# A change to a kernel

A Trainium2 kernel in Tile for eight cores. Each change is traced through the code before it is run; then its result is given, and at the end why.

## The inputs

From the reference program:

~~~python
D_MODEL = 1024
BATCH = 1
SEQ = 512
DEPTH = 2
GRID_W = 64
CTX_LEN = 256
N_MIXERS = 2
N_CONV_LAYERS = (DEPTH + 1) // 2
N_NA_LAYERS = DEPTH // 2
CONV_WIDTH = 31
NA_HEADS = 16
NA_HEAD_DIM = D_MODEL // NA_HEADS
NA_KH = 8
NA_KW = 16
NA_KB_W = 2 * NA_KW
NA_NCB = GRID_W // NA_KW
D_FF = ((8 * D_MODEL // 3 + 127) // 128) * 128
FFN_CONV_WIDTH = 3
N_MOD = 6
RMS_EPS = 1e-6
LN_EPS = 1e-5
NEG_INF = -1e30
kernel_name = 'hybrid_conv_natten_dit_block'
_drawn_inputs = setup_float32
def setup_float32(seed: int = 0) -> dict:
    key = jax.random.key(0)
    ks = iter(jax.random.split(key, 32))
    D, F = D_MODEL, D_FF
    def nrm(shape, s):
        return jax.random.normal(next(ks), shape, jnp.float32) * s
    def gain(shape):
        return 1.0 + nrm(shape, 0.05)
    return {
        'x': nrm((BATCH, SEQ, D), 1.0),
        'c': nrm((BATCH, D), 1.0),
        'ctx': nrm((BATCH, CTX_LEN, D), 1.0),
        'c_ctx': nrm((D,), 1.0),
        'mod_w': nrm((DEPTH, D, N_MOD * D), 0.5 * D ** -0.5),
        'mod_b': nrm((DEPTH, N_MOD * D), 0.02),
        'mix_pre_g': gain((DEPTH, D)),
        'mix_post_g': gain((DEPTH, D)),
        'ffn_pre_g': gain((DEPTH, D)),
        'ffn_post_g': gain((DEPTH, D)),
        'cv_w_pw1': nrm((N_CONV_LAYERS, D, 2 * D), D ** -0.5),
        'cv_b_pw1': nrm((N_CONV_LAYERS, 2 * D), 0.02),
        'cv_w_dw': nrm((N_CONV_LAYERS, CONV_WIDTH, D), CONV_WIDTH ** -0.5),
        'cv_b_dw': nrm((N_CONV_LAYERS, D), 0.02),
        'cv_ln_g': gain((N_CONV_LAYERS, D)),
        'cv_ln_b': nrm((N_CONV_LAYERS, D), 0.02),
        'cv_w_pw2': nrm((N_CONV_LAYERS, D, D), D ** -0.5),
        'cv_b_pw2': nrm((N_CONV_LAYERS, D), 0.02),
        'na_w_qkv': nrm((N_NA_LAYERS, D, 3 * D), D ** -0.5),
        'na_w_o': nrm((N_NA_LAYERS, D, D), D ** -0.5),
        'na_rpb': nrm((N_NA_LAYERS, NA_HEADS, 2 * NA_KH - 1, 2 * NA_KW - 1), 0.5),
        'ffn_w_up': nrm((DEPTH, D, 2 * F), D ** -0.5),
        'ffn_w_dw': nrm((DEPTH, FFN_CONV_WIDTH, F), FFN_CONV_WIDTH ** -0.5),
        'ffn_b_dw': nrm((DEPTH, F), 0.02),
        'ffn_w_down': nrm((DEPTH, F, D), F ** -0.5),
    }
def setup_float32(seed=0):
    import zlib
    import numpy as np
    out = dict(_drawn_inputs(seed))
    spreads = {}
    factors = {'mix_pre_g': 2.71,
     'mix_post_g': 2.726,
     'ffn_post_g': 2.815,
     'cv_b_pw1': 8.0,
     'cv_b_dw': 3.941,
     'cv_ln_g': 2.868,
     'cv_ln_b': 7.479,
     'cv_b_pw2': 4.441,
     'ffn_b_dw': 7.896}
    for name, (base, spread) in spreads.items():
        noise = np.random.default_rng([zlib.crc32(name.encode()), seed]).standard_normal(out[name].shape)
        drawn = base * np.exp(spread * noise) if base else spread * noise
        out[name] = jnp.asarray(drawn.astype(out[name].dtype))
    for name, factor in factors.items():
        out[name] = (out[name] * factor).astype(out[name].dtype)
    return out
def setup_inputs():
    return {k: jnp.asarray(v).astype(jnp.bfloat16) for k, v in setup_float32(0).items()}
~~~

## The kernel

This version passes the check below. Lines that stand in the diff are not repeated here, as marked.

~~~python
import numpy as np
import ml_dtypes
from concourse import mybir
from concourse.masks import make_identity
import concourse.bass as bass
BF = mybir.dt.bfloat16
F32 = mybir.dt.float32
A = mybir.AluOpType
AF = mybir.ActivationFunctionType
AX = mybir.AxisListType
G8 = [list(range(8))]
ALL = ("core_a", "core_b", "hbm")
KT = 8
def input_shard_spec():
    return {
        "x": (None, ALL, None),
        "ctx": (None, ALL, None),
        "cv_w_dw": (None, None, ALL),
        "cv_b_dw": (None, ALL),
        "ffn_w_dw": (None, None, ALL),
        "ffn_b_dw": (None, ALL),
        "ffn_w_down": (None, ALL, None),
        "na_rpb": (None, ALL, None, None),
    }
class St:
    def __init__(self, name, n, cond):
        self.name, self.n, self.N, self.c = name, n, 8 * n, cond
def kernel(tc, ins, outs):
    nc = tc.nc
    out = outs[0]
    ins = {k: v[:] for k, v in ins.items()}
    V, S, PE, GP, SP = nc.vector, nc.scalar, nc.tensor, nc.gpsimd, nc.sync
    lat, ctx = St("l", 64, 0), St("c", 32, 1)
    streams = (lat, ctx)
    anti_np = np.ascontiguousarray(np.eye(128, dtype=ml_dtypes.bfloat16)[::-1])
    mask = np.zeros((128, 3, 8, 32), np.float32)
    for v, (q0, ks) in enumerate([(0, 0), (16, 8), (48, 32)]):
        for p in range(128):
            qc = q0 + 15 - (p % 16)
            c0 = min(max(qc - 8, 0), 48)
            for j in range(32):
                if not (c0 <= ks + j < c0 + 16):
                    mask[p, v, :, j] = -1e30
    consts_np = np.concatenate([anti_np, mask.reshape(128, 768).astype(ml_dtypes.bfloat16)], axis=1)
    consts_d = nc.inline_tensor(consts_np, name="consts_tab")
    with (
        tc.sbuf_pool(name="sb", bufs=1) as sb,
        tc.psum_pool(name="mm", bufs=5) as pmm,
# ... lines 49 to 54 stand in the diff
        def W(name, shape, dt=BF, tag=None, bufs=1):
            return wk.tile(shape, dt, name=name, tag=tag or name, bufs=bufs)
        def mm_ps(dt=F32):
            return pmm.tile([128, 512], dt, name="mmps", tag="mm")
        def sm_ps(dt=F32):
            return psm.tile([128, 512 if dt == F32 else 1024], dt, name="smps", tag="sm")
        pid = SP.partition_id()
        identt = T("identt", [128, 128])
        make_identity(nc, identt[:])
        ident = identt[:]
        mod_w = ins["mod_w"]
        w1d = ins["cv_w_pw1"][0]
        def kp(ap):
# ... lines 68 to 76 stand in the diff
        xt = T("xt", [96, 1024])
        SP.dma_start(xt[0:64], ins["x"][0])
# ... lines 79 to 101 stand in the diff
            return r.unsqueeze(1).to_broadcast([128, 8, n])
        def mean_sq(st, sq):
            ps = sm_ps()
            for k in range(KT):
                PE.matmul(ps[:, 0:st.n], lhsT=ones[:], rhs=sq[:, k], start=(k == 0), stop=(k == KT - 1))
# ... lines 107 to 120 stand in the diff
            shared[name] = t
            return t
        m0a = D("m0a", [128, 8, 2 * 2], F32)
        m0b = D("m0b", [128, 8, 4 * 2], F32)
        m1 = D("m1", [128, 8, 6 * 2], F32)
        for st in streams:
            st.xg = D("xg" + st.name, [128, 8, 8 * st.n])
            st.vg = D("vg" + st.name, [128, 8, st.n])
            st.ag = [[D(f"ag{l}{st.name}{h}", [128, 8, 4 * st.n]) for h in range(2)] for l in range(2)]
            st.nch = 4 if st is lat else 2
            st.rs = [[D(f"rs0{st.name}{i}", [128, 8, 8 // st.nch * st.n]) for i in range(st.nch)]]
        lat.ag.append([D(f"ag2l{h}", [128, 8, 256]) for h in range(2)])
        lat.rs.append([D(f"rs1l{i}", [128, 8, 128]) for i in range(4)])
        og = D("og", [128, 8, 64])
        fin = D("fin", [128, 8, 512])
        with tc.collective(replica_groups=G8, shared_outs=[t[:] for t in shared.values()], sems=len(shared)) as cc:
            sems = dict(zip(shared, cc.sems))
            def allgather(name, src):
                d = shared[name]
                inc = cc.remote_dma_broadcast_einops(d[:], src, remote_sem=sems[name], repeat="R p f -> S p R f")
                cc.wait_inc(sems[name], inc, acquire=[d[:]])
            def alltoall(name, src):
                d = shared[name]
                inc = cc.remote_dma_broadcast_einops(d[:], src, remote_sem=sems[name], rearrange="R p S f -> S p R f")
# ... lines 145 to 159 stand in the diff
            xv = xT_ps[:, 0:768].rearrange("p (k t) -> p k t", k=8)
            lat.x = T("xl", [128, 8, 64], F32)
            ctx.x = T("xc", [128, 8, 32], F32)
            V.tensor_copy(lat.x[:], xv[:, :, 0:64])
            V.tensor_copy(ctx.x[:], xv[:, :, 64:96])
            v2T_ps = sm_ps(BF)
            PE.transpose(v2T_ps[:, 0:44], v2[:], ident[0:44, 0:44])
            v2T = T("v2T", [128, 44], F32)
            V.tensor_copy(v2T[:], v2T_ps[:, 0:44])
            def mods(w, ntile, mb, dst):
                ps = sm_ps()
                for j in range(ntile):
                    for k in range(KT):
                        PE.matmul(ps[:, 2 * j:2 * j + 2], lhsT=w[:, k, j * 128:(j + 1) * 128], rhs=cs[:, k],
                                  start=(k == 0), stop=(k == KT - 1))
                mo = T("mo" + dst, [128, ntile, 2], F32)
                V.tensor_tensor(mo[:], ps[:, 0:2 * ntile].rearrange("p (j c) -> p j c", c=2),
                                mb.unsqueeze(2).to_broadcast([128, ntile, 2]), op=A.add)
# ... lines 178 to 188 stand in the diff
            for t in range(31):
                V.tensor_scalar(dg[:, t], ident, v2T[:, 12 + t:13 + t], None, op0=A.mult)
            def mcol(m, i, c):
                return m[:].rearrange("p r (j c) -> p (r j) c", c=2)[:, 8 * i:8 * i + 8, c]
            sh1 = T("sh1", [128, 8, 2])
            V.tensor_copy(sh1[:], m0a[:].rearrange("p r (j c) -> p (r j) c", c=2)[:, 0:8])
            b1 = T("b1", [128, 2, 2], F32)
            ps = sm_ps()
            for h in range(2):
                for k in range(KT):
                    PE.matmul(ps[:, 2 * h:2 * h + 2], lhsT=w1[:, k, h * 128:(h + 1) * 128], rhs=sh1[:, k],
                              start=(k == 0), stop=(k == KT - 1))
            V.tensor_tensor(b1[:], ps[:, 0:4].rearrange("p (h c) -> p h c", c=2),
                            v2T[:, 2:4].unsqueeze(2).to_broadcast([128, 2, 2]), op=A.add)
            for st in streams:
                st.g1 = T("g1" + st.name, [128, 8], F32)
                V.scalar_tensor_tensor(st.g1[:], mcol(m0a, 1, st.c), 1.0, v2T[:, 4:12], op0=A.add, op1=A.mult)
                st.w1 = T("w1" + st.name, [128, 8, 256])
                for k in range(KT):
                    V.tensor_scalar(st.w1[:, k], w1[:, k], st.g1[:, k:k + 1], None, op0=A.mult)
            for st in streams:
                N, n = st.N, st.n
                pa, pg = mm_ps(), mm_ps()
                for h, p in ((1, pg), (0, pa)):
                    for k in range(KT):
                        st.first = PE.matmul(p[:, 0:N], lhsT=st.w1[:, k, h * 128:(h + 1) * 128],
                                  rhs=st.xg[:].rearrange("p r (k t) -> p r k t", k=8)[:, :, k],
                                  start=(k == 0), stop=(k == KT - 1))
                sg = W("sg" + st.name, [128, N], BF)
                S.activation(sg[:], pg[:, 0:N], AF.Sigmoid, bias=b1[:, 1, st.c:st.c + 1], scale=1.0)
                st.u = T("u" + st.name, [128, N + 30])
# ... lines 220 to 245 stand in the diff
                for t in range(31):
                    PE.matmul(pc[:, 0:N], lhsT=dg[:, t], rhs=st.u[:, t:t + N], start=(t == 0), stop=(t == 30))
                st.v = T("v" + st.name, [128, 8, n])
# ... lines 249 to 283 stand in the diff
            rp = T("rp", [30, 64])
            V.memset(rp[:], 0.0)
            SP.dma_start(rp[:, 16:47], ins["na_rpb"][0].rearrange("h a b -> (h a) b"))
            rscr = drp.tile([2, 15, 64], BF, name="rscr")
            SP.dma_start(rscr[:].rearrange("h a b -> (h a) b"), rp[:])
            wide = T("wide", [128, 2, 8, 48])
            base = rscr[:]
            for h in range(2):
                for r in range(8):
# ... lines 293 to 303 stand in the diff
                    V.scalar_tensor_tensor(t[:], mcol(m, i, st.c), 1.0, vec(gi, l), op0=A.add, op1=A.mult)
# ... lines 305 to 325 stand in the diff
                    st.sent = V.tensor_tensor(a[:, kk], t[:, kk], sh[:, kk].unsqueeze(2).to_broadcast([128, 4, n]), op=A.add)
                    allgather(name + str(h), a[:, kk].rearrange("p k t -> p (k t)"))
            def kview(agt):
                vs = [a[:].rearrange("p r (k t) -> p r k t", k=4) for a in agt]
                return [vs[k // 4][:, :, k % 4] for k in range(KT)]
            def ffn(st, l, agt, rst):
# ... lines 332 to 361 stand in the diff
                    for mi in range(cpm):
                        m = c * cpm + mi
                        pd = mm_ps()
                        for j, (h, w) in enumerate(hs):
                            PE.matmul(pd[:, 0:N], lhsT=wdn[l][0:w, j, m * 128:(m + 1) * 128], rhs=h[0:w], start=(j == 0), stop=(j == 2))
                        pdv = pd[:, 0:N].rearrange("p (r t) -> p r t", r=8)
                        if mi % 2:
                            V.tensor_copy(snd[:, :, mi], pdv)
                        else:
                            S.activation(snd[:, :, mi], pdv, AF.Copy)
                    alltoall(rst[c], snd[:].rearrange("p r m t -> p r (m t)"))
# ... lines 373 to 383 stand in the diff
                st.gpost2 = coef(0, 3, "gpo2", st, m0b, 3, False)
                st.sh2 = mcol(m0b, 1, st.c)
# ... lines 386 to 392 stand in the diff
                ms_ps = mean_sq(st, sq)
                m2 = W("m2" + st.name, [128, n], F32)
                V.tensor_tensor(m2[:], mu[:], mu[:], op=A.mult)
                V.tensor_tensor(m2[:], ms_ps, m2[:], op=A.subtract)
# ... lines 397 to 432 stand in the diff
            sh2 = mcol(m1, 3, 0)
            al = kview(lat.ag[1])
            ac_ = kview(ctx.ag[1])
            att = T("att", [128, 4096], tag="xgl")
            qz = att[:, 0:1024].rearrange("p (h f) -> p h f", h=2)
            V.memset(qz[64:128, 0], 0.0)
            V.memset(qz[0:64, 1], 0.0)
            kT_ = att[:, 1024:1536]
            kc = att[:, 1536:1792]
            vl = att[:, 2048:3072].rearrange("p (a b) -> p a b", a=8)
            vc = att[:, 1792:2048].rearrange("p (a b) -> p a b", a=2)
            def proj(o, src, N):
                p = mm_ps()
                for k in range(KT):
                    PE.matmul(p[:, 0:N], lhsT=wqkv[:, k, o * 128:(o + 1) * 128], rhs=src[k], start=(k == 0), stop=(k == KT - 1))
                return p
            def blk(ap):
                return ap.rearrange("p (r b c) -> p b r c", b=4, c=16)
            p = proj(0, al, 512)
            V.tensor_scalar(qz[0:64, 0].rearrange("p (b r c) -> p b r c", b=4, r=8), blk(p[0:64]), 0.125, None, op0=A.mult)
# ... lines 453 to 459 stand in the diff
            for n4 in range(4):
                src = pv[:, :, kst[n4]:kst[n4] + 32]
                if n4 % 2:
# ... lines 463 to 522 stand in the diff
            V.tensor_copy(xb[:], lat.x[:])
            xo_ps = sm_ps(BF)
            for k in range(KT):
                hp = slice(64 * (k // 4), 64 * (k // 4) + 64)
                PE.transpose(xo_ps[hp, (k % 4) * 128:(k % 4 + 1) * 128], xb[:, k], ident)
            xo = T("xo", [128, 512])
            V.tensor_copy(xo[:], xo_ps[:, 0:512])
            allgather("fin", xo[:])
            ov = out[0].rearrange("(r t) (h d) -> h t r d", r=8, h=2)
            for h in range(2):
                SP.dma_start(ov[h], fin[64 * h:64 * h + 64])
~~~

## The check

Each version is built for the chip and then run in the instruction-level simulator with its race detector on. The run must end, and the outputs must be finite and agree with the reference within bounds. A version can fail by a data race, a semaphore race, a deadlock, NaN or inf, wrong values, a read of memory that it has not written, or a refusal by the build. The simulator fills memory that was never written with NaN and refuses most reads of bytes that still belong to an earlier tile. Tile gives a tile its slot at its first write; tiles of one tag take their slots in the order in which the code first writes them, while other ready work may be reordered; a deadlock over slots is found when the kernel is built. The race detector takes semaphore waits and drains, with what follows from them, as order. Queue order serves between TensorE's matmuls and transposes, except in the row-tile case below; on another engine it does not order a compute instruction's write after an earlier compute instruction's read, whatever the distance. It also counts as data races, when nothing orders them, two engines on one PSUM bank and 32-partition quadrant, reads included; two matmuls from different row tiles of one tiling mode into one bank and quadrant; and two Pool instructions in which different Q7 cores both read or both write the same 16 partitions, the cores being counted from each operand's start partition. A wait on an engine's compute instruction covers its earlier compute instructions. Most reads of SBUF or PSUM bytes last written under another tensor's name are refused, padding included.

## Change 1, to the kernel above

~~~diff
--- before.py
+++ after.py
@@ -49,6 +49,7 @@
         tc.psum_pool(name="sm", bufs=3) as psm,
         tc.tile_pool(name="dr", bufs=1, space=bass.MemoryType.DRAM) as drp,
         tc.sbuf_pool(name="wk", bufs=1) as wk,
+        tc.manual_schedule(engines={mybir.EngineType.SP}),
     ):
         def T(name, shape, dt=BF, tag=None):
             return sb.tile(shape, dt, name=name, tag=tag or name)
@@ -68,9 +69,18 @@
             return ap.rearrange("(k p) c -> p k c", p=128)
         def krow(ap):
             return ap.rearrange("(k p) -> k p", p=128)
+        SYNC = mybir.DependencyInfo(mybir.DependencyClass.Sync, mybir.DependencyReason.DATA)
+        chain = []
         def gate(d, on):
-            tc.add_manual_dep(d.ins, on.ins.name, mybir.DependencyInfo(mybir.DependencyClass.Sync, mybir.DependencyReason.DATA),
-                              reason="load order")
+            tc.add_manual_dep(d.ins, on.ins.name, SYNC, reason="load order")
+        def load(dst, src, on=None):
+            d = SP.dma_start(dst, src)
+            if on is not None:
+                gate(d, on)
+            if len(chain) >= 3:
+                gate(d, chain[-3])
+            chain.append(d)
+            return d
         crow = T("crow", [16, 128])
         SP.dma_start(crow[0:8], krow(ins["c"][0]))
         S.dma_start(crow[8:16], krow(ins["c_ctx"]))
@@ -79,23 +89,27 @@
         S.dma_start(xt[64:96], ins["ctx"][0])
         mw0a = T("mw0a", [128, 8, 256])
         SP.dma_start(mw0a[:], kp(mod_w[0, :, bass.ds(pid * 256, 256)]))
+        v2 = T("v2", [44, 128])
+        SP.dma_start(v2[0:2], krow(ins["mod_b"][0, bass.ds(pid * 256, 256)]))
+        SP.dma_start(v2[2:4], ins["cv_b_pw1"][0].rearrange("(h q) -> h q", h=2)[:, bass.ds(pid * 128, 128)])
         w1 = T("w1", [128, 8, 256])
         SP.dma_start(w1[:, :, 128:256], kp(w1d[:, bass.ds(pid * 128 + 1024, 128)]))
         SP.dma_start(w1[:, :, 0:128], kp(w1d[:, bass.ds(pid * 128, 128)]))
-        v2 = T("v2", [44, 128])
-        SP.dma_start(v2[0:2], krow(ins["mod_b"][0, bass.ds(pid * 256, 256)]))
-        for h in range(2):
-            SP.dma_start(v2[2 + h:3 + h], ins["cv_b_pw1"][:, bass.ds(pid * 128 + 1024 * h, 128)])
         S.dma_start(v2[4:12], krow(ins["mix_pre_g"][0]))
         S.dma_start(v2[12:43], ins["cv_w_dw"][0])
         S.dma_start(v2[43:44], ins["cv_b_dw"])
         ones = T("ones", [128, 128])
         V.memset(ones[:], 1.0 / 1024)
-        one1 = T("one1", [1, 64])
-        V.memset(one1[:], 1.0)
         eps_r, eps_l = T("eps_r", [128, 1], F32), T("eps_l", [128, 1], F32)
         V.memset(eps_r[:], 1e-6)
         V.memset(eps_l[:], 1e-5)
+        dmy = T("dmy", [128, 8], F32)
+        sel = T("sel", [8, 8, 64])
+        V.tensor_copy(sel[:], ident[0:8, 0:8].unsqueeze(2).to_broadcast([8, 8, 64]))
+        def table(func, after, slot):
+            w = after.shape[0]
+            S.activation(dmy[0:w, slot:slot + 1], after, func, bias=eps_l[0:w, 0:1], scale=0.0)
+        table(AF.Silu, eps_r[:, 0:1], 0)
         def bc_t(g, n):
             return g.unsqueeze(2).to_broadcast([128, 8, n])
         def bc_k(r, n):
@@ -107,14 +121,10 @@
             return ps[:, 0:st.n]
         def rstd_of(st, ps, eps):
             l = W("lnv" + st.name, [128, st.n], F32)
-            S.activation(l[:], ps, AF.Ln, bias=eps[:, 0:1], scale=1.0)
+            S.activation(l[:], ps, AF.Sqrt, bias=eps[:, 0:1], scale=1.0)
             r = W("rst" + st.name, [128, st.n], F32)
-            S.activation(r[:], l[:], AF.Exp, scale=-0.5)
+            V.reciprocal(r[:], l[:])
             return r
-        def square(st, src):
-            sq = W("sq" + st.name, [128, 8, st.n], BF)
-            S.activation(sq[:], src, AF.Square)
-            return sq
         shared = {}
         def D(name, shape, dt=BF):
             t = T(name, shape, dt)
@@ -145,15 +155,9 @@
                 cc.wait_inc(sems[name], inc, acquire=[d[:]])
             cT_ps = sm_ps(BF)
             PE.transpose(cT_ps[:, 0:16], crow[:], ident[0:16, 0:16])
-            cT = T("cT", [128, 16], F32)
-            V.tensor_copy(cT[:], cT_ps[:, 0:16])
-            ce = T("ce", [128, 16], F32)
-            S.activation(ce[:], cT[:], AF.Exp, scale=-1.0)
-            V.tensor_scalar(ce[:], ce[:], 1.0, None, op0=A.add)
-            V.reciprocal(ce[:], ce[:])
             cs = T("cs", [128, 8, 2])
-            V.tensor_tensor(cs[:].rearrange("p k c -> p c k"), cT[:].rearrange("p (c k) -> p c k", c=2),
-                            ce[:].rearrange("p (c k) -> p c k", c=2), op=A.mult)
+            S.activation(cs[:].rearrange("p k c -> p c k"), cT_ps[:, 0:16].rearrange("p (c k) -> p c k", c=2), AF.Silu)
+            table(AF.Sqrt, cs[:, 0, 0:1], 1)
             xT_ps = sm_ps(BF)
             for k in range(KT):
                 PE.transpose(xT_ps[:, k * 96:(k + 1) * 96], xt[:, k * 128:(k + 1) * 128], ident[0:96, 0:96])
@@ -178,11 +182,33 @@
                 allgather(dst, mo[:].rearrange("p j c -> p (j c)"))
             mods(mw0a, 2, v2T[:, 0:2], "m0a")
             for st in streams:
-                sq = square(st, st.x[:])
+                sq = W("sq" + st.name, [128, 8, st.n], BF)
+                S.activation(sq[:], st.x[:], AF.Square)
                 r = rstd_of(st, mean_sq(st, sq), eps_r)
-                st.xn = T("xn" + st.name, [128, 8, st.n])
-                V.tensor_tensor(st.xn[:], st.x[:], bc_k(r[:], st.n), op=A.mult)
+                st.xn = T("xn" + st.name, [128, 8, st.n], tag="xn" + st.name)
+                st.sent = V.tensor_tensor(st.xn[:], st.x[:], bc_k(r[:], st.n), op=A.mult)
                 allgather("xg" + st.name, st.xn[:].rearrange("p k t -> p (k t)"))
+            table(AF.Sigmoid, r[:, 0:1], 2)
+            late = ctx.sent
+            mw0b = T("mw0b", [128, 8, 512], tag="mw")
+            for h in range(4):
+                load(mw0b[:, 2 * h:2 * h + 2], kp(mod_w[0, 256 * h:256 * h + 256, bass.ds(pid * 512 + 2048, 512)]), late)
+            v1 = T("v1", [90, 128])
+            for i, nm in enumerate(["mix_pre_g", "mix_post_g", "ffn_pre_g", "ffn_post_g"]):
+                SP.dma_start(v1[16 * i:16 * i + 16], ins[nm].rearrange("l (k p) -> (l k) p", p=128))
+            for i, nm in enumerate(["cv_ln_g", "cv_ln_b"]):
+                SP.dma_start(v1[64 + 8 * i:72 + 8 * i], krow(ins[nm][0]))
+            SP.dma_start(v1[80:84], krow(ins["mod_b"][0, bass.ds(pid * 512 + 2048, 512)]))
+            SP.dma_start(v1[84:90], krow(ins["mod_b"][1, bass.ds(pid * 768, 768)]))
+            bpw2 = T("bpw2", [8, 128])
+            SP.dma_start(bpw2[:], krow(ins["cv_b_pw2"][0]))
+            wp2 = T("wp2", [128, 8, 1024], tag="wbig")
+            for h in range(8):
+                load(wp2[:, h], ins["cv_w_pw2"][0, 128 * h:128 * h + 128])
+            v3 = T("v3", [8, 352])
+            for l in range(2):
+                SP.dma_start(v3[4 * l:4 * l + 3], ins["ffn_w_dw"][l])
+                SP.dma_start(v3[4 * l + 3:4 * l + 4], ins["ffn_b_dw"][l:l + 1])
             def vec(i, l):
                 return v1T[:, 16 * i + 8 * l:16 * i + 8 * l + 8]
             dg = T("dg", [128, 31, 128])
@@ -220,26 +246,7 @@
                 V.memset(st.u[:, 0:15], 0.0)
                 V.memset(st.u[:, N + 15:N + 30], 0.0)
                 V.scalar_tensor_tensor(st.u[:, 15:15 + N], pa[:, 0:N], b1[:, 0, st.c:st.c + 1], sg[:], op0=A.add, op1=A.mult)
-            late = lat.first
-            mw0b = T("mw0b", [128, 8, 512], tag="mw")
-            for h in range(2):
-                gate(SP.dma_start(mw0b[:, 4 * h:4 * h + 4], kp(mod_w[0, 512 * h:512 * h + 512, bass.ds(pid * 512 + 2048, 512)])), late)
-            v1 = T("v1", [98, 128])
-            for i, nm in enumerate(["mix_pre_g", "mix_post_g", "ffn_pre_g", "ffn_post_g"]):
-                gate(S.dma_start(v1[16 * i:16 * i + 16], ins[nm].rearrange("l (k p) -> (l k) p", p=128)), late)
-            for i, nm in enumerate(["cv_ln_g", "cv_ln_b", "cv_b_pw2"]):
-                S.dma_start(v1[64 + 8 * i:72 + 8 * i], krow(ins[nm][0]))
-            SP.dma_start(v1[88:92], krow(ins["mod_b"][0, bass.ds(pid * 512 + 2048, 512)]))
-            SP.dma_start(v1[92:98], krow(ins["mod_b"][1, bass.ds(pid * 768, 768)]))
-            v3 = T("v3", [8, 352])
-            for l in range(2):
-                S.dma_start(v3[4 * l:4 * l + 3], ins["ffn_w_dw"][l])
-                S.dma_start(v3[4 * l + 3:4 * l + 4], ins["ffn_b_dw"][l:l + 1])
-            bpw2 = T("bpw2", [1, 1024])
-            S.dma_start(bpw2[:], ins["cv_b_pw2"])
-            wp2 = T("wp2", [128, 8, 1024], tag="wbig")
-            for h in range(8):
-                SP.dma_start(wp2[:, h], ins["cv_w_pw2"][0, 128 * h:128 * h + 128])
+            table(AF.Sqrt, sg[:, 0:1], 3)
             for st in streams:
                 N, n = st.N, st.n
                 pc = mm_ps()
@@ -249,35 +256,36 @@
                 st.ev = S.activation(st.v[:].rearrange("p r t -> p (r t)"), pc[:, 0:N], AF.Identity, bias=v2T[:, 43:44], scale=1.0)
                 alltoall("vg" + st.name, st.v[:])
             v1T_ps = sm_ps(BF)
-            PE.transpose(v1T_ps[:, 0:98], v1[:], ident[0:98, 0:98])
-            v1T = T("v1T", [128, 98], F32)
-            V.tensor_copy(v1T[:], v1T_ps[:, 0:98])
+            PE.transpose(v1T_ps[:, 0:90], v1[:], ident[0:90, 0:90])
+            v1T = T("v1T", [128, 90], F32)
+            V.tensor_copy(v1T[:], v1T_ps[:, 0:90])
             v3T = T("v3T", [128, 3, 8], F32)
             v3T_ps = sm_ps(BF)
             for j in range(3):
                 w = 128 if j < 2 else 96
                 PE.transpose(v3T_ps[0:w, 8 * j:8 * j + 8], v3[:, j * 128:j * 128 + w], ident[0:8, 0:8])
                 V.tensor_copy(v3T[0:w, j], v3T_ps[0:w, 8 * j:8 * j + 8])
-            ln_g, ln_b = v1T[:, 64:72], v1T[:, 72:80]
-            mods(mw0b, 4, v1T[:, 88:92], "m0b")
+            lnb = T("lnb", [128, 16])
+            V.tensor_copy(lnb[:], v1T_ps[:, 64:80])
+            ln_g, ln_b = lnb[:, 0:8], lnb[:, 8:16]
+            mods(mw0b, 4, v1T[:, 80:84], "m0b")
             wup, wdn = [], []
             def load_ffn(l, on):
                 u = T(f"wup{l}", [128, 8, 704], tag="wup")
                 for q in range(2):
                     for h in range(2):
-                        d = SP.dma_start(u[:, 4 * q:4 * q + 4, 352 * h:352 * h + 352],
-                                         kp(ins["ffn_w_up"][l, 512 * q:512 * q + 512, bass.ds(pid * 352 + 2816 * h, 352)]))
-                        gate(d, on)
+                        load(u[:, 4 * q:4 * q + 4, 352 * h:352 * h + 352],
+                                         kp(ins["ffn_w_up"][l, 512 * q:512 * q + 512, bass.ds(pid * 352 + 2816 * h, 352)]), on)
                 dn = T(f"wdn{l}", [128, 3, 1024], tag="wdn")
                 for j in range(3):
                     w = 128 if j < 2 else 96
-                    SP.dma_start(dn[0:w, j], ins["ffn_w_down"][l, 128 * j:128 * j + w])
+                    load(dn[0:w, j], ins["ffn_w_down"][l, 128 * j:128 * j + w])
                 wup.append(u)
                 wdn.append(dn)
-            load_ffn(0, lat.ev)
+            load_ffn(0, None)
             mw1 = T("mw1", [128, 8, 768], tag="mw")
             for h in range(4):
-                SP.dma_start(mw1[:, 2 * h:2 * h + 2], kp(mod_w[1, 256 * h:256 * h + 256, bass.ds(pid * 768, 768)]))
+                load(mw1[:, 2 * h:2 * h + 2], kp(mod_w[1, 256 * h:256 * h + 256, bass.ds(pid * 768, 768)]))
             cst = T("cst", [128, 896])
             SP.dma_start(cst[:], consts_d[:])
             anti = cst[:, 0:128]
@@ -293,11 +301,6 @@
                     src = bass.AP(tensor=base.tensor, offset=base.offset + h * 960 + r * 64,
                                   ap=[[1, 16], [64, 8], [1, 48]])
                     SP.dma_start(wide[16 * r:16 * r + 16, h], src)
-            btm = T("btm", [128, 2, 3, 256])
-            for v, off in enumerate([16, 8, 0]):
-                for h in range(2):
-                    GP.tensor_tensor(btm[:, h, v].rearrange("p (k j) -> p k j", k=8), wide[:, h, :, off:off + 32],
-                                     cst[:, 128 + 256 * v:384 + 256 * v].rearrange("p (k j) -> p k j", k=8), op=A.add)
             def coef(l, i, name, st, m, gi, plus1):
                 t = T(name + str(l) + st.name, [128, 8], F32)
                 if plus1:
@@ -305,21 +308,36 @@
                 else:
                     V.tensor_tensor(t[:], mcol(m, i, st.c), vec(gi, l), op=A.mult)
                 return t
-            def post_add(st, y, gpost):
+            def post_add(st, chunks, gpost):
                 n = st.n
-                sq = square(st, y)
+                sq = W("sq" + st.name, [128, 8, n], BF)
                 t = W("pt" + st.name, [128, 8, n], F32, tag="pt" + st.name)
-                V.tensor_tensor(t[:], y, bc_t(gpost, n), op=A.mult)
-                r = rstd_of(st, mean_sq(st, sq), eps_r)
-                V.tensor_tensor(t[:], t[:], bc_k(r[:], n), op=A.mult)
-                V.tensor_tensor(st.x[:], st.x[:], t[:], op=A.add)
-            def pre_send(st, gpre, sh, name):
+                ps = sm_ps()
+                for k0, k1, y in chunks:
+                    S.activation(sq[:, k0:k1], y, AF.Square)
+                    V.tensor_tensor(t[:, k0:k1], y, gpost[:, k0:k1].unsqueeze(2).to_broadcast([128, k1 - k0, n]), op=A.mult)
+                    for k in range(k0, k1):
+                        PE.matmul(ps[:, 0:n], lhsT=ones[:], rhs=sq[:, k], start=(k == 0), stop=(k == KT - 1))
+                r = rstd_of(st, ps[:, 0:n], eps_r)
+                for h in range(2):
+                    kk = slice(4 * h, 4 * h + 4)
+                    V.tensor_tensor(t[:, kk], t[:, kk], r[:].unsqueeze(1).to_broadcast([128, 4, n]), op=A.mult)
+                    V.tensor_tensor(st.x[:, kk], st.x[:, kk], t[:, kk], op=A.add)
+            def pre_send(st, gpre, sh, name, nxt=None):
                 n = st.n
-                sq = square(st, st.x[:])
-                t = W("pt" + st.name, [128, 8, n], F32, tag="pt" + st.name)
-                V.tensor_tensor(t[:], st.x[:], bc_t(gpre, n), op=A.mult)
-                r = rstd_of(st, mean_sq(st, sq), eps_r)
-                a = T("a" + name, [128, 8, n])
+                sq = W("sq" + st.name, [128, 8, n], BF)
+                t = W("xg" + st.name, [128, 8, n], BF)
+                ps = sm_ps()
+                for h in range(2):
+                    kk = slice(4 * h, 4 * h + 4)
+                    S.activation(sq[:, kk], st.x[:, kk], AF.Square)
+                    GP.tensor_tensor(t[:, kk], st.x[:, kk], gpre[:, kk].unsqueeze(2).to_broadcast([128, 4, n]), op=A.mult)
+                    for k in range(4 * h, 4 * h + 4):
+                        PE.matmul(ps[:, 0:n], lhsT=ones[:], rhs=sq[:, k], start=(k == 0), stop=(k == KT - 1))
+                r = rstd_of(st, ps[:, 0:n], eps_r)
+                if nxt is not None:
+                    table(nxt, r[:, 0:1], 4)
+                a = T("a" + name, [128, 8, n], tag="xn" + st.name)
                 for h in range(2):
                     kk = slice(4 * h, 4 * h + 4)
                     V.tensor_tensor(t[:, kk], t[:, kk], r[:].unsqueeze(1).to_broadcast([128, 4, n]), op=A.mult)
@@ -332,30 +350,41 @@
                 N, n = st.N, st.n
                 av = kview(agt)
                 hs = []
-                for j in range(3):
+                gpt, pvt = {}, {}
+                c0 = 4 * l
+                def gate_up(j):
                     w = 128 if j < 2 else 96
                     pg = mm_ps()
                     for k in range(KT):
                         PE.matmul(pg[0:w, 0:N], lhsT=wup[l][:, k, j * 128:j * 128 + w], rhs=av[k],
                                   start=(k == 0), stop=(k == KT - 1))
-                    gp = W("gp" + st.name, [128, N + 2], BF, tag="gp", bufs=2)
+                    gp = W("gp" + st.name, [128, N + 2], BF, tag="gp", bufs=3)
                     V.memset(gp[:, 0:1], 0.0)
                     V.memset(gp[:, N + 1:N + 2], 0.0)
                     S.activation(gp[0:w, 1:N + 1], pg[0:w, 0:N], AF.Copy)
+                    ac = W("ac" + st.name, [128, N], F32, tag="ac", bufs=2)
+                    V.tensor_scalar(ac[0:w], gp[0:w, 0:N], v3T[0:w, j, c0:c0 + 1], v3T[0:w, j, c0 + 3:c0 + 4], op0=A.mult, op1=A.add)
+                    for t in (1, 2):
+                        V.scalar_tensor_tensor(ac[0:w], gp[0:w, t:t + N], v3T[0:w, j, c0 + t:c0 + t + 1], ac[0:w], op0=A.mult, op1=A.add)
+                    ge = W("ge" + st.name, [128, N], BF, tag="ge", bufs=3)
+                    S.activation(ge[0:w], ac[0:w], AF.Gelu_apprx_tanh)
+                    gpt[j] = ge
+                def val_up(j):
+                    w = 128 if j < 2 else 96
                     pv = mm_ps()
                     for k in range(KT):
                         PE.matmul(pv[0:w, 0:N], lhsT=wup[l][:, k, 352 + j * 128:352 + j * 128 + w], rhs=av[k],
                                   start=(k == 0), stop=(k == KT - 1))
-                    ac = W("ac" + st.name, [128, N], F32, tag="ac", bufs=2)
-                    c0 = 4 * l
-                    V.tensor_scalar(ac[0:w], gp[0:w, 0:N], v3T[0:w, j, c0:c0 + 1], v3T[0:w, j, c0 + 3:c0 + 4], op0=A.mult, op1=A.add)
-                    for t in (1, 2):
-                        V.scalar_tensor_tensor(ac[0:w], gp[0:w, t:t + N], v3T[0:w, j, c0 + t:c0 + t + 1], ac[0:w], op0=A.mult, op1=A.add)
-                    ge = W("ge" + st.name, [128, N], BF, tag="ge", bufs=2)
-                    S.activation(ge[0:w], ac[0:w], AF.Gelu_apprx_tanh)
                     h = W(f"h{j}" + st.name, [128, N], BF)
-                    V.tensor_tensor(h[0:w], ge[0:w], pv[0:w, 0:N], op=A.mult)
+                    V.tensor_tensor(h[0:w], gpt[j][0:w], pv[0:w, 0:N], op=A.mult)
                     hs.append((h, w))
+                gate_up(0)
+                gate_up(1)
+                val_up(0)
+                gate_up(2)
+                val_up(1)
+                val_up(2)
+                table(AF.Sqrt, gpt[2][0:96, 0:1], 5)
                 cpm = 8 // st.nch
                 for c in range(st.nch):
                     snd = W("snd" + st.name, [128, 8, cpm, n], BF, tag="snd", bufs=2)
@@ -373,11 +402,13 @@
                 pf = sm_ps()
                 f = pf[:, 0:8 * n]
                 cw = cpm * n
+                chunks = []
                 for c in range(st.nch):
                     d = shared[rst[c]]
                     for R in range(8):
                         PE.matmul(f[:, c * cw:(c + 1) * cw], lhsT=ident, rhs=d[:, R], start=(R == 0), stop=(R == 7))
-                return f.rearrange("p (k t) -> p k t", k=8)
+                    chunks.append((c * cpm, (c + 1) * cpm, f[:, c * cw:(c + 1) * cw].rearrange("p (k t) -> p k t", t=n)))
+                return chunks
             for st in streams:
                 st.gpost1 = coef(0, 0, "gpo1", st, m0b, 1, False)
                 st.gpre2 = coef(0, 2, "gpr2", st, m0b, 2, True)
@@ -386,7 +417,8 @@
             for st in streams:
                 n = st.n
                 vg = st.vg
-                sq = square(st, vg[:])
+                sq = W("sq" + st.name, [128, 8, n], BF)
+                S.activation(sq[:], vg[:], AF.Square)
                 mu_ps = mean_sq(st, vg[:])
                 mu = W("mu" + st.name, [128, n], F32)
                 V.tensor_copy(mu[:], mu_ps)
@@ -397,36 +429,42 @@
                 z = W("z" + st.name, [128, 8, n], F32, tag="pt" + st.name)
                 V.tensor_tensor(z[:], vg[:], bc_k(mu[:], n), op=A.subtract)
                 r = rstd_of(st, m2[:], eps_l)
-                V.tensor_tensor(z[:], z[:], bc_k(r[:], n), op=A.mult)
-                V.tensor_tensor(z[:], z[:], bc_t(ln_g, n), op=A.mult)
-                V.tensor_tensor(z[:], z[:], bc_t(ln_b, n), op=A.add)
-                e = W("e" + st.name, [128, 8, n], F32)
-                S.activation(e[:], z[:], AF.Exp, scale=-1.0)
-                V.tensor_scalar(e[:], e[:], 1.0, None, op0=A.add)
-                V.reciprocal(e[:], e[:])
-                h = W("hh" + st.name, [128, 8, n], BF)
-                V.tensor_tensor(h[:], z[:], e[:], op=A.mult)
+                table(AF.Silu, r[:, 0:1], 6)
+                zb = W("zb" + st.name, [128, 8, n], BF, tag="xg" + st.name)
+                hh = W("hh" + st.name, [128, 8, n], BF)
+                for h in range(2):
+                    kk = slice(4 * h, 4 * h + 4)
+                    V.tensor_tensor(zb[:, kk], z[:, kk], r[:].unsqueeze(1).to_broadcast([128, 4, n]), op=A.mult)
+                    V.tensor_tensor(zb[:, kk], zb[:, kk], ln_g[:, kk].unsqueeze(2).to_broadcast([128, 4, n]), op=A.mult)
+                    V.tensor_tensor(zb[:, kk], zb[:, kk], ln_b[:, kk].unsqueeze(2).to_broadcast([128, 4, n]), op=A.add)
+                    S.activation(hh[:, kk], zb[:, kk], AF.Silu)
+                table(AF.Sqrt, hh[:, 4, 0:1], 7)
                 py = sm_ps()
+                PE.matmul(py[:, 0:8 * n].rearrange("p (k t) -> p k t", t=n), lhsT=bpw2[:], rhs=sel[:, :, 0:n], start=True, stop=False)
                 y = py[:, 0:8 * n].rearrange("p (k t) -> p k t", k=8)
                 for m in range(8):
                     for k in range(KT):
-                        PE.matmul(y[:, m], lhsT=wp2[:, k, m * 128:(m + 1) * 128], rhs=h[:, k], start=(k == 0), stop=False)
-                    PE.matmul(y[:, m], lhsT=bpw2[0:1, m * 128:(m + 1) * 128], rhs=one1[0:1, 0:n], start=False, stop=True)
-                post_add(st, y, st.gpost1[:])
-                pre_send(st, st.gpre2[:], st.sh2, "ag0" + st.name)
-            mods(mw1, 6, v1T[:, 92:98], "m1")
+                        PE.matmul(y[:, m], lhsT=wp2[:, k, m * 128:(m + 1) * 128], rhs=hh[:, k], start=False, stop=(m == 7 and k == KT - 1))
+                post_add(st, [(0, 4, y[:, 0:4]), (4, 8, y[:, 4:8])], st.gpost1[:])
+                pre_send(st, st.gpre2[:], st.sh2, "ag0" + st.name, AF.Gelu_apprx_tanh if st is lat else None)
+            mods(mw1, 6, v1T[:, 84:90], "m1")
             wqkv = T("wqkv", [128, 8, 384], tag="dg")
             for h in range(3):
-                gate(SP.dma_start(wqkv[:, :, h * 128:(h + 1) * 128], kp(ins["na_w_qkv"][0, :, bass.ds(pid * 128 + 1024 * h, 128)])), lat.sent)
+                load(wqkv[:, :, h * 128:(h + 1) * 128], kp(ins["na_w_qkv"][0, :, bass.ds(pid * 128 + 1024 * h, 128)]), lat.sent)
             wo = T("wo", [128, 8, 1024], tag="wbig")
             for h in range(8):
-                SP.dma_start(wo[:, h], ins["na_w_o"][0, 128 * h:128 * h + 128])
+                load(wo[:, h], ins["na_w_o"][0, 128 * h:128 * h + 128])
             for st in streams:
                 f = ffn(st, 0, st.ag[0], [f"rs0{st.name}{i}" for i in range(st.nch)])
                 post_add(st, f, st.gpost2[:])
                 gp = coef(1, 1, "gpr1", st, m1, 0, True)
-                pre_send(st, gp[:], mcol(m1, 0, st.c), "ag1" + st.name)
-            load_ffn(1, lat.sent)
+                pre_send(st, gp[:], mcol(m1, 0, st.c), "ag1" + st.name, AF.Exp if st is ctx else None)
+            load_ffn(1, None)
+            btm = T("btm", [128, 2, 3, 256])
+            for v, off in enumerate([16, 8, 0]):
+                for h in range(2):
+                    V.tensor_tensor(btm[:, h, v].rearrange("p (k j) -> p k j", k=8), wide[:, h, :, off:off + 32],
+                                     cst[:, 128 + 256 * v:384 + 256 * v].rearrange("p (k j) -> p k j", k=8), op=A.add)
             gpost1 = coef(1, 2, "gpo1b", lat, m1, 1, False)
             gpre2 = coef(1, 4, "gpr2b", lat, m1, 2, True)
             gpost2 = coef(1, 5, "gpo2b", lat, m1, 3, False)
@@ -453,7 +491,49 @@
             S.activation(qz[64:128, 1].rearrange("p (b r c) -> p b r c", b=4, r=8), blk(p[64:128]), AF.Copy, scale=0.125)
             p = proj(1, al, 512)
             S.activation(kT_[:], p[:], AF.Copy)
+            p = proj(1, ac_, 256)
+            V.tensor_copy(kc[:], p[:, 0:256])
             kst = [0, 8, 24, 32]
+            oT = T("oT", [128, 8, 64])
+            kv = kT_[:].rearrange("p (r c) -> p r c", c=64)
+            U = {}
+            def score(u):
+                n4, h = u // 2, u % 2
+                lq = qz[:, h, n4 * 128:(n4 + 1) * 128]
+                ps_ = mm_ps()
+                PE.matmul(ps_[:, 0:256], lhsT=lq, rhs=kv[:, :, kst[n4]:kst[n4] + 32], start=True, stop=False)
+                PE.matmul(ps_[:, 0:256], lhsT=anti, rhs=btm[:, h, (0, 1, 1, 2)[n4]], start=False, stop=True)
+                PE.matmul(ps_[:, 256:512], lhsT=lq, rhs=kc[:], start=True, stop=True)
+                nm = W("nm", [128, 1], F32, bufs=3)
+                V.tensor_reduce(nm[:], ps_[:], axis=AX.X, op=A.max, negate=True)
+                pr = W("pr", [128, 512], BF, bufs=3)
+                sm_ = W("sume", [128, 1], F32, bufs=3)
+                S.activation(pr[:], ps_[:], AF.Exp, bias=nm[:, 0:1], scale=1.0, accum_out=sm_[:])
+                rs_ = W("rsum", [128, 1], F32, bufs=3)
+                V.reciprocal(rs_[:], sm_[:])
+                dgr = W("dgr", [128, 128], BF, bufs=4)
+                V.tensor_scalar(dgr[:], ident, rs_[:, 0:1], None, op0=A.mult)
+                U[u] = [pr, dgr]
+            def trans(u):
+                pr, dgr = U[u]
+                pt = mm_ps()
+                for b in range(4):
+                    PE.matmul(pt[:, b * 128:(b + 1) * 128], lhsT=pr[:, b * 128:(b + 1) * 128], rhs=dgr[:], start=True, stop=True)
+                pT = W("pT", [128, 4, 128], BF, bufs=3)
+                S.activation(pT[:, 0:2].rearrange("p a b -> p (a b)"), pt[:, 0:256], AF.Copy)
+                V.tensor_copy(pT[:, 2:4].rearrange("p a b -> p (a b)"), pt[:, 256:512])
+                U[u] = pT
+            def pv_out(u):
+                n4, h = u // 2, u % 2
+                pT = U[u]
+                po = sm_ps()
+                for b in range(4):
+                    lv = vl[:, 2 * n4 + b] if b < 2 else vc[:, b - 2]
+                    PE.matmul(po[:, 0:128], lhsT=lv, rhs=pT[:, b], start=(b == 0), stop=(b == 3))
+                hp = slice(64 * h, 64 * h + 64)
+                V.tensor_copy(oT[hp, :, n4 * 16:n4 * 16 + 16], po[hp, 0:128].rearrange("p (r c) -> p r c", r=8))
+            score(0)
+            score(1)
             vT = att[:, 3072:4096].rearrange("p (b r c) -> p b r c", b=4, r=8)
             p = proj(2, al, 512)
             pv = p[:].rearrange("p (r c) -> p r c", c=64)
@@ -463,60 +543,35 @@
                     V.tensor_copy(vT[:, n4], src)
                 else:
                     S.activation(vT[:, n4], src, AF.Copy)
+            p = proj(2, ac_, 256)
+            vcT = T("vcT", [128, 256])
+            S.activation(vcT[:], p[:, 0:256], AF.Copy)
             pt8 = sm_ps(BF)
             vTf = vT[:].rearrange("p b r c -> p (b r c)")
             for g in range(8):
                 PE.transpose(pt8[:, g * 128:(g + 1) * 128], vTf[:, g * 128:(g + 1) * 128], ident)
             V.tensor_copy(vl[:].rearrange("p a b -> p (a b)"), pt8[:])
-            p = proj(1, ac_, 256)
-            S.activation(kc[:], p[:, 0:256], AF.Copy)
-            p = proj(2, ac_, 256)
-            vcT = T("vcT", [128, 256])
-            V.tensor_copy(vcT[:], p[:, 0:256])
             pt2 = sm_ps(BF)
             for g in range(2):
                 PE.transpose(pt2[:, g * 128:(g + 1) * 128], vcT[:, g * 128:(g + 1) * 128], ident)
             V.tensor_copy(vc[:].rearrange("p a b -> p (a b)"), pt2[:, 0:256])
-            oT = T("oT", [128, 8, 64])
-            kv = kT_[:].rearrange("p (r c) -> p r c", c=64)
-            for n4 in range(4):
-                for h in range(2):
-                    lq = qz[:, h, n4 * 128:(n4 + 1) * 128]
-                    ps_ = mm_ps()
-                    PE.matmul(ps_[:, 0:256], lhsT=lq, rhs=kv[:, :, kst[n4]:kst[n4] + 32], start=True, stop=False)
-                    PE.matmul(ps_[:, 0:256], lhsT=anti, rhs=btm[:, h, (0, 1, 1, 2)[n4]], start=False, stop=True)
-                    PE.matmul(ps_[:, 256:512], lhsT=lq, rhs=kc[:], start=True, stop=True)
-                    nm = W("nm", [128, 1], F32, bufs=2)
-                    V.tensor_reduce(nm[:], ps_[:], axis=AX.X, op=A.max, negate=True)
-                    pr = W("pr", [128, 512], BF, bufs=2)
-                    sm_ = W("sume", [128, 1], F32, bufs=2)
-                    S.activation(pr[:], ps_[:], AF.Exp, bias=nm[:, 0:1], scale=1.0, accum_out=sm_[:])
-                    rs_ = W("rsum", [128, 1], F32, bufs=2)
-                    V.reciprocal(rs_[:], sm_[:])
-                    dgr = W("dgr", [128, 128], BF, bufs=2)
-                    V.tensor_scalar(dgr[:], ident, rs_[:, 0:1], None, op0=A.mult)
-                    pt = mm_ps()
-                    for b in range(4):
-                        PE.matmul(pt[:, b * 128:(b + 1) * 128], lhsT=pr[:, b * 128:(b + 1) * 128], rhs=dgr[:], start=True, stop=True)
-                    pT = W("pT", [128, 4, 128], BF, bufs=2)
-                    if h:
-                        V.tensor_copy(pT[:].rearrange("p a b -> p (a b)"), pt[:])
-                    else:
-                        S.activation(pT[:].rearrange("p a b -> p (a b)"), pt[:], AF.Copy)
-                    po = sm_ps()
-                    for b in range(4):
-                        lv = vl[:, 2 * n4 + b] if b < 2 else vc[:, b - 2]
-                        PE.matmul(po[:, 0:128], lhsT=lv, rhs=pT[:, b], start=(b == 0), stop=(b == 3))
-                    hp = slice(64 * h, 64 * h + 64)
-                    V.tensor_copy(oT[hp, :, n4 * 16:n4 * 16 + 16], po[hp, 0:128].rearrange("p (r c) -> p r c", r=8))
+            for i in range(2, 11):
+                if i < 8:
+                    score(i)
+                if i == 8:
+                    table(AF.Sqrt, U[7][0][:, 0:1], 0)
+                if 0 <= i - 2 < 8:
+                    trans(i - 2)
+                if 0 <= i - 3 < 8:
+                    pv_out(i - 3)
             alltoall("og", oT[:])
             py = sm_ps()
             y = py[:].rearrange("p (k t) -> p k t", k=8)
             for m in range(8):
                 for k in range(KT):
                     PE.matmul(y[:, m], lhsT=wo[:, k, m * 128:(m + 1) * 128], rhs=og[:, k], start=(k == 0), stop=(k == KT - 1))
-            post_add(lat, y, gpost1[:])
-            pre_send(lat, gpre2[:], sh2, "ag2l")
+            post_add(lat, [(0, 4, y[:, 0:4]), (4, 8, y[:, 4:8])], gpost1[:])
+            pre_send(lat, gpre2[:], sh2, "ag2l", AF.Gelu_apprx_tanh)
             f = ffn(lat, 1, lat.ag[2], [f"rs1l{i}" for i in range(4)])
             post_add(lat, f, gpost2[:])
             xb = T("xb", [128, 8, 64])
~~~

### Trace

1. Hunks in order.
   - `tc.manual_schedule` is added for SP.
   - `load` chains each DMA to the third previous one.
   - The `v2` loads move earlier and two of them merge. `one1` is dropped; `dmy`, `sel` and `table` are added.
   - `rstd_of` becomes Sqrt plus reciprocal, and `square` is removed. `cs` becomes a Silu read from PSUM.
   - `xn` gets a tag, later shared by `a`. The `mw0b`, `v1`, `bpw2`, `wp2` and `v3` loads move before the conv. `v1` shrinks to 90 rows and `lnb` is added.
   - `btm` moves from GP to V, and later in the code.
   - `post_add` takes chunks. `pre_send` works in halves, with a GP product.
   - `ffn` is staggered: `gp` and `ge` get 3 buffers.
   - The LN tail is in bf16 with Silu. The pw2 bias becomes one K=8 matmul.
   - Attention becomes a software pipeline over `score`, `trans`, `pv_out`.

2. Can SP, now in code order, stall on something behind it? The first blocking entry is `load(mw0b..., late)` with `late = ctx.sent`. `ctx.sent` needs `xt`, `ones`, `eps_r`, `ident`; `xt` is loaded earlier, on SP and S. The chain trips: loads 0 to 2 have no chain gate, load 3 waits on load 0, and the later ones go back three in the same queue. Every edge points backward.

3. Slot waits on SP.
   - `mw1` (tag `mw`) waits for readers of `mw0b`, which are the matmuls of `mods(mw0b, 4, ...)`, written earlier; these read `cs` and `mw0b`.
   - `wqkv` (tag `dg`) waits for the conv matmuls and `lat.sent`, both earlier in the code.
   - `wo` (tag `wbig`) waits for the ctx pw2 matmuls, whose inputs `wp2` and `bpw2` were queued before.
   - `load_ffn(1, None)` follows both `ffn(st, 0, ...)` calls, and `wdn0` was queued long before.
   No tile is first written before its predecessor's last use in code, so the cycle does not form. Which engine issues the collective sends is not printed; their code order is consistent in either case.

4. Are the moved vectors still indexed right? `v1` rows are 0 to 63 for four gains, 64 to 79 for `cv_ln_g` and `cv_ln_b`, 80 to 83 and 84 to 89 for `mod_b`: 90 in all, each row loaded. The readers are `v1T[:, 80:84]`, `v1T[:, 84:90]`, `lnb` from columns 64:80, and `vec` below 64. The transpose uses `ident[0:90, 0:90]`. `v2[2:4]` reads the 2048 biases as [2,1024] at `pid * 128`, the same elements as 1024*h + pid*128. Indices agree.

5. Bias matmul. `bpw2` is [8,128]; `sel[k', k, t]` is the identity in k', k. The output at (p, k, t) is `bpw2[k, p]`, the bias of feature 128k+p, matching `y[:, m]`. `start=True` writes all 8n columns (512 for lat, 256 for ctx) and sets their bits, so each `start=False` matmul adds, as the PSUM page of the Trainium skill describes. No later `start=True` reaches that bank before it is read. Does `stop` only at m=7 matter for `y[:, 0:4]`? The same page says the last flag has no observable effect on hardware, and both chunk reads of `y` come after the m=7 matmul in the code. The K=8 operand starts at row 0 and the others use all 128 rows: not two row tiles of one mode. The sum is right.

6. PSUM sharing in `post_add`: S squares `y` and V multiplies `y` in the same bank, and `trans` has S copy `pt[:, 0:256]` while V copies `pt[:, 256:512]`. Would those collide? Tile serialises any same-bank pair of two engines inside one tensor, so the pairs are ordered. In `ffn` all identity matmuls into `pf` come before the chunk reads; a later chunk's `start=True` clears bits but keeps data, and chunk 0 is complete by then.

7. Chunk shapes. lat: `nch` 4, `cpm` 2, cw 128, chunks (0,2) to (6,8). ctx: `nch` 2, `cpm` 4, cw 128, chunks (0,4), (4,8). The ones-matmul runs k=0..7 once, start at 0, stop at 7. Both halves of `t` and `st.x` are covered. The `sm` slots needed together are `py` or `pf`, plus `ps`: two of three.

8. GP product: `st.x` F32 in SBUF, `gpre` from `coef` in SBUF, output bf16 SBUF. No PSUM operand. All operands start at partition 0, so each Q7 core keeps to its own 16 partitions in both halves. V then rewrites `t` after a tracked dependency.

9. Shared tag `xn`: `a` reuses bytes whose earlier reader is a remote send. ag0, ag1 and, for lat, ag2 follow in code order; the slot is released only after every accessor, including the send. The send goes through `cc`, on Tile's tiles, and receivers write distinct `D` buffers. The Trainium skill does not say how Tile tracks that send. The only printed grounds are the general release rule, and no printed line breaks it.

10. `ffn` order: gates 0, 1, value 0, gate 2, values 1, 2. Live `ge` peak at 3 with 3 buffers if value 0 is delayed; `ac` 2 is consumed inside each gate. `table` reads `gpt[2][0:96, 0:1]`, written on `ge[0:96]`. `hs` is appended 0, 1, 2, as the down projection expects.

11. Attention pipeline. Before the loop: scores 0, 1; `kc` is now copied before `score(0)`, and `btm` is written before. i=2: score 2, trans 0. i=3: score 3 needs the `pr` slot of unit 0, last read by trans 0 already; pv 0 runs. i=8: `U[7][0]` is still the `pr` list entry, since trans 7 comes at i=9; trans 6, pv 5. i=10: pv 7 only. `pT` live at most two of three, `dgr` three of four. `vl`, `vc` are filled before the loop. All eight units write distinct `oT` slices.

12. `table` calls: scale 0, bias `eps_l` 1e-5, on written finite columns (`eps_r`, `r`, `sg`, `cs`, `hh`, `gpt[2]`, `pr`); Sqrt, Exp, Silu, Sigmoid, Gelu stay finite. `dmy` is only written, each partition span matching `after`.

13. Numerics: 1/sqrt(ms+eps) equals the old exp(-0.5 ln). Silu replaces z/(1+e^-z). For `cs`, columns (c k) of `cT_ps` map to `cs` "p c k" as before. `zb`, `lnb` and `t` in bf16 add rounding of a few parts in a thousand, on values rounded to bf16 for the matmuls anyway. The bound itself is not shown.

14. Removed names: `one1`, `square`, `lat.ev`, `bc_t` have no remaining printed use that lacks a definition. Space: added buffers of about 8 KiB per partition against `e`, separate `a` tiles and the wide `bpw2` removed, roughly even.

15. Weighing: no certain fault was found. The riskiest new access is the K=8 bias write followed by `start=False` partial regions, closed by `start=True, stop=False` covering all of `0:8 * n`. Next come the shared `xn` slot behind remote sends, and bf16 rounding. The forecast is a pass, with residual risk in the unseen handling of sends and manual scheduling.

Verdict before the run: it passes the check (chance of passing: 77 in 100).

### Result

The version passed the check.

## Why change 1 passed

A near version read memory that it had not written, or went out of bounds:

~~~text
concourse.bass_interp.WorkerFailure: Worker process crashed during simulation: 1 (exit code 1), 2 (exit code 1), 3 (exit code 1), 4 (exit code 1), 5 (exit code 1), 6 (exit code 1), 7 (exit code 1), 8 (exit code 1)
Worker 1 raised RuntimeError: Attempt to read data for sbuf tensor gel_1038 (id: 139) accessed memory that's partially uninitialized
(The other workers' errors are in this exception's `raised`, and on stderr.)
~~~

From that version to this one:

~~~diff
--- before.py
+++ after.py
@@ -108,5 +108,6 @@
         V.tensor_copy(sel[:], ident[0:8, 0:8].unsqueeze(2).to_broadcast([8, 8, 64]))
         def table(func, after, slot):
-            S.activation(dmy[:, slot:slot + 1], after, func, bias=eps_l[:, 0:1], scale=0.0)
+            w = after.shape[0]
+            S.activation(dmy[0:w, slot:slot + 1], after, func, bias=eps_l[0:w, 0:1], scale=0.0)
         table(AF.Silu, eps_r[:, 0:1], 0)
         def bc_t(g, n):
@@ -384,5 +385,5 @@
                 val_up(1)
                 val_up(2)
-                table(AF.Sqrt, gpt[2][:, 0:1], 5)
+                table(AF.Sqrt, gpt[2][0:96, 0:1], 5)
                 cpm = 8 // st.nch
                 for c in range(st.nch):
~~~

The place that could most easily have broken is the `table` call after the up projections in `ffn`. For `j = 2` the width is `w = 128 if j < 2 else 96`, so `S.activation(ge[0:w], ac[0:w], AF.Gelu_apprx_tanh)` writes only partitions 0 to 95 of a 128-partition `ge` tile, and `gpt[2]` is that tile.

The near version passed `gpt[2][:, 0:1]`, so ScalarE read partitions 96 to 127, which nothing had written under that name. Its message names `gel_1038` as "partially uninitialized", which fits the tile named `"ge" + st.name` for the lat stream. `scale=0.0` does not help, because the operand is still read.

Here `gpt[2][0:96, 0:1]` stops at the written rows. With `w = after.shape[0]`, `dmy[0:w, ...]` and `eps_l[0:w, 0:1]` take the same 96 partitions, so input, bias and output agree. The other `after` operands span 128 written partitions. The rule, that most reads of bytes not written under that tensor's name are refused, comes from the stated check and the message.

On a chip. No chip run of this version is shown, and a pass in the simulator leaves that open.

The trace in hindsight. The forecast was right. Steps 10 and 12 decided it: they match `gpt[2][0:96, 0:1]` to `ge[0:96]` and the span of `dmy` to `after`.

Step 15 is weak: it ranks "the K=8 bias write" riskiest, whereas the near version broke at the `table` read.

Step 10's "`ac` 2 is consumed inside each gate" and "`ge` peak at 3" recount correctly: three `ge` tiles, `bufs=3`.

Step 9 rested on a general release rule. Step 13 is wrong to count `lnb` among the added roundings: it copies `v1T_ps`, which is already bf16, so that copy is exact. Step 14 lists `bc_t` and `lat.ev` as removed, yet `def bc_t` and `st.ev =` still stand; only their uses are gone. Step 14's "about 8 KiB" was an estimate, not a sum.

The pass settles the open doubts on space and on slots in SP order at the build, and those on the send behind the `xn` slot and the bf16 bounds for this simulator run only.

To carry over. When a change adds a dummy activation that reads a tile only to force a table load, compare the partitions it reads with those the last, narrower tile really wrote, and give output and bias the same span; here a scale of zero did not excuse the read.
